# A change to a kernel

A Trainium2 kernel in Tile. Each change is traced through the code before it is run; then its result is given, and at the end why.

## The inputs

From the reference program:

~~~python
D_MODEL = 2048
BATCH = 1
SEQ = 512
DEPTH = 1
N_MIXERS = 4
D_FF = 4 * D_MODEL
NORM_EPS = 1e-6
FNET_GROUPS = 8
FNET_GC = D_MODEL // FNET_GROUPS
CONV_WIDTH = 31
GRID_W = 64
NA_HEADS = 16
NA_HEAD_DIM = D_MODEL // NA_HEADS
NA_WIN_H = 8
NA_WIN_W = 16
NA_QCOLS = 16
NA_KBAND = 2 * NA_WIN_W
S5_GC = 16
S5_GROUPS = D_MODEL // S5_GC
S5_STATE = 64
kernel_name = "hybrid_fnet_conformer_natten_s5_encoder"
~~~

The reference program's inputs, by name, type and shape:

~~~text
x: float32 [1, 512, 2048]
mix_norm: float32 [1, 2048]
fnet_w: float32 [1, 2048, 2048]
fnet_b: float32 [1, 2048]
conv_w_in: float32 [0, 2048, 4096]
conv_b_in: float32 [0, 4096]
conv_w_dw: float32 [0, 31, 2048]
conv_b_dw: float32 [0, 2048]
conv_ln_g: float32 [0, 2048]
conv_ln_b: float32 [0, 2048]
conv_w_out: float32 [0, 2048, 2048]
conv_b_out: float32 [0, 2048]
na_w_qkv: float32 [0, 2048, 6144]
na_q_gain: float32 [0, 128]
na_k_gain: float32 [0, 128]
na_rpb: float32 [0, 16, 15, 31]
na_w_o: float32 [0, 2048, 2048]
s5_w_in: float32 [0, 2048, 2048]
s5_a_re: float32 [0, 2, 128, 64]
s5_a_im: float32 [0, 2, 128, 64]
s5_log_dt: float32 [0, 2, 128]
s5_b_re: float32 [0, 2, 128, 64, 16]
s5_b_im: float32 [0, 2, 128, 64, 16]
s5_c_re: float32 [0, 2, 128, 16, 64]
s5_c_im: float32 [0, 2, 128, 16, 64]
s5_d: float32 [0, 128, 16]
s5_w_glu: float32 [0, 2048, 4096]
mlp_norm: float32 [1, 2048]
mlp_w1: float32 [1, 2048, 8192]
mlp_w2: float32 [1, 8192, 2048]
~~~

## The kernel

This version passes the check below.

~~~python
from contextlib import ExitStack
import numpy as np
import concourse.bass as bass
import concourse.tile as tile
from concourse import mybir
from concourse._compat import with_exitstack
F32 = mybir.dt.float32
F32R = mybir.dt.float32r
AF = mybir.ActivationFunctionType
ALU = mybir.AluOpType
P = 128
S = 512
D = 2048
DFF = 8192
G = 8
GC = D // G
EPS = 1e-6
NP = 258
NQ = 256
NT = P + 2 + P
NF = D // P
ZR = 40
AHEAD = 2
WARM = 10
WL0_AFTER = 11
FOLDS = (4, 5, 6, 7)
LOWS = (9, 9)
START = "zxc"
ADDED = (0, 1, 2)
SUM_AT = 5
HIGH0 = (6, 7)
SPLIT_WX = 11
X_COLS = 3
X_SPLIT = 5
HIGH1 = 2
LOW1 = (3, 3)
RAW_V = (0, 2, 4)
ORDERED = (mybir.EngineType.PE, mybir.EngineType.Activation, mybir.EngineType.DVE, mybir.EngineType.Pool)
NU = 64
RUNS = [(1, 0, 1), (2, 0, 2), (3, 0, 3)] + [(p, 4 * j + p, 4) for j in range(3) for p in range(4)]
RUNS += [(0, 12, 4), (1, 13, 3), (2, 14, 2), (3, 15, 1)]
UNITS2 = [(i, p, q, q == at, q == at + n - 1) for i, (p, at, n) in enumerate(RUNS) for q in range(at, at + n)]
BLK = 7 * 256
T1, T3, B11, T4, T2, B21, B22, B12 = range(8)
U1, U3, U2, U4, A11, A21, A22, A12 = range(8)
PRODUCTS2 = (("P1", 0, 0, A11), ("P2", 0, 1, A21), ("P4", 0, 2, U4), ("P6", 1, 2, U2), ("P7", 1, 0, U3), ("P5", 1, 3, U1), ("P3", 1, 1, A22))
PRODUCTS = (("P1", 0, 0, B11), ("P2", 0, 1, B21), ("P4", 0, 2, T4), ("P6", 1, 2, T2), ("P7", 1, 0, T3), ("P5", 1, 3, T1), ("P3", 1, 1, B22))
ROW_AT = [61, 62, 64, 65, 67, 68, 70, 72, *range(73, 120, 2)]
ASIDE_AT = (106, 110, 114, 118)
ORTHO = 1.0 / float(np.sqrt(S * GC))
_A = np.arange(128)
_B = np.r_[128, 255:128:-1]
_GROUPS = np.arange(G)[:, None] * GC
_COLS = (_GROUPS[:, :, None] + np.stack([_A, _B])[None]).ravel()
_HALF = np.arange(128)
_FIRST = np.r_[_HALF, 128, 256 - _HALF[1:]]
_ORDER = np.r_[_FIRST, S - _FIRST[1:], 256]
_C1 = [("cc", P + 1), ("ss", P - 1)]
_C2 = [("tab", 4 * NT), ("zq", 1), ("sx", 1)]
_C3 = [("ex", G * P)]
def _offsets(parts):
    off, at = {}, 0
    for name, n in parts:
        off[name] = at
        at += n
    return off, at
def _constants():
    c = np.arange(P)
    odd = (c % 2).astype(np.float64)
    cc = np.cos(2 * np.pi * ((c[:, None] * c[None, :]) % GC) / GC)
    cc[0] = 1 - odd
    cc[:, 0] = 1 - odd
    ss = np.sin(2 * np.pi * ((c[:, None] * c[None, :]) % GC) / GC)
    c1 = [cc, odd[:, None], ss[:, 1:]]
    kp = np.r_[_HALF, 128, 0]
    kq = np.r_[128, _HALF[1:]]
    tabs = []
    for t in range(4):
        n = _ORDER.reshape(2, P, 2)[t // 2, :, t % 2, None]
        tabs += [np.cos(2 * np.pi * ((n * kp) % S) / S) * ORTHO, np.sin(2 * np.pi * ((n * kq) % S) / S) * ORTHO]
    zq = np.ones((P, 1))
    zq[0] = 0.0
    sx = np.where((np.arange(P)[:, None] % 16) < G, 1.0, -1.0)
    c2 = [*tabs, zq, sx]
    ex = np.zeros((P, G, P))
    for g in range(G):
        ex[g, g] = odd
        ex[32 + g, g] = odd
    c3 = [ex.reshape(P, G * P)]
    return [np.concatenate(v, 1).astype(np.float32) for v in ([np.eye(P)], c1, c2, c3)]
@with_exitstack
def fnet_mlp_kernel(ctx: ExitStack, tc, xt, xz, g2t, bt, wl, wx, w1, w2, c0, c1, c2, c3, act_d, acc_d, out):
    nc = tc.nc
    small = ctx.enter_context(tc.tile_pool(name="small", bufs=1))
    wraw = ctx.enter_context(tc.tile_pool(name="wraw", bufs=2))
    wspl = ctx.enter_context(tc.tile_pool(name="wspl", bufs=2))
    tmp = ctx.enter_context(tc.tile_pool(name="tmp", bufs=1))
    mix = ctx.enter_context(tc.tile_pool(name="mix", bufs=2))
    ps = ctx.enter_context(tc.tile_pool(name="ps", bufs=8, space=bass.MemoryType.PSUM))
    keep = ctx.enter_context(tc.tile_pool(name="keep", bufs=1))
    def f32(t):
        return t.bitcast(F32)
    def bank():
        return ps.tile([P, 512], F32, name="ps")
    def load_w(src):
        raw = wraw.tile([P, D], F32, name="raw", tag="raw")
        nc.sync.dma_start(out=raw, in_=src)
        return raw
    def w_tiles():
        hi = wspl.tile([P, D], F32R, name="w_hi", tag="w_hi")
        lo = wspl.tile([P, D], F32R, name="w_lo", tag="w_lo")
        return hi, lo
    def split_w(raw, hi=None, lo=None):
        if hi is None:
            hi, lo = w_tiles()
        nc.scalar.copy(out=hi, in_=raw)
        nc.vector.tensor_tensor(out=lo, in0=raw, in1=f32(hi), op=ALU.subtract)
        return hi, lo
    def mm3(out_ps, l_hi, l_lo, r_hi, r_lo, start, stop):
        nc.tensor.matmul(out_ps, l_hi, r_hi, start=start, stop=False)
        nc.tensor.matmul(out_ps, l_hi, r_lo, start=False, stop=False)
        nc.tensor.matmul(out_ps, l_lo, r_hi, start=False, stop=stop)
    def rsqrt(v, r, y, t):
        nc.scalar.activation(out=t, in_=v, func=AF.Sqrt)
        nc.vector.reciprocal(out=y, in_=t)
        nc.vector.tensor_tensor(out=t, in0=y, in1=y, op=ALU.mult)
        nc.vector.tensor_tensor(out=t, in0=t, in1=v, op=ALU.mult)
        nc.vector.tensor_scalar(out=t, in0=t, scalar1=-0.5, scalar2=1.5, op0=ALU.mult, op1=ALU.add)
        nc.vector.tensor_tensor(out=r, in0=y, in1=t, op=ALU.mult)
        return r
    def in_program_order(first):
        info = mybir.DependencyInfo(mybir.DependencyClass.NoSync, mybir.DependencyReason.DATA)
        ahead = {}
        for ins in nc.cur_bb.bb.instructions[first:]:
            if ins.engine in ORDERED:
                if ins.engine in ahead:
                    tc.add_manual_dep(ins, ahead[ins.engine], info, reason="program order")
                ahead[ins.engine] = ins.name
    start = len(nc.cur_bb.bb.instructions)
    warm = small.tile([P, 1], F32, name="warm")
    nc.vector.memset(warm, 1.0)
    nc.scalar.activation(out=warm, in_=warm, func=AF.Sqrt)
    all_ones = small.tile([P, P], F32, name="all_ones")
    nc.vector.memset(all_ones, 1.0)
    idle_ps = bank()
    for _ in range(WARM):
        nc.tensor.matmul(idle_ps[:, :P], all_ones, all_ones, start=True, stop=True)
    sums = tmp.tile([P, D], F32, name="sums", tag="sums")
    c0_sb = small.tile([P, P + NF], F32, name="c0_sb")
    g2_sb = small.tile([P, NF], F32, name="g2_sb")
    b_sb = small.tile([P, NF], F32, name="b_sb")
    blk_a = ctx.enter_context(tc.tile_pool(name="blk_a", bufs=3, side="right"))
    def columns(n):
        t = blk_a.tile([P, 3602], F32R, name="cols", tag="blk_a")
        at = 0
        def take(w):
            nonlocal at
            at += w
            return t[:, at - w:at]
        return take
    take = [columns(i) for i in range(3)]
    p_hi = [take[0](NP) for g in range(G)]
    p_lo = [take[1](NP) for g in range(G)]
    qs = [take[g // 5](NQ) for g in range(15)] + [take[2](NQ)]
    q_hi, q_lo = qs[:G], qs[G:]
    xs = take[0](NP)
    wxs = take[2](D)
    ph = tc.alloc_tile_pool(name="ph", bufs=1, side="right")
    ph2 = tc.alloc_tile_pool(name="ph2", bufs=2, side="right")
    o1, n1 = _offsets(_C1)
    o2, n2 = _offsets(_C2)
    o3, n3 = _offsets(_C3)
    ident, g1_sb = c0_sb[:, :P], c0_sb[:, P:]
    c1_sb = ph.tile([P, n1], F32, name="c1_sb")
    c2_sb = ph.tile([P, n2], F32, name="c2_sb")
    ex_r = ph.tile([P, G * P], F32R, name="ex_r")
    x3 = [keep.tile([P, 3, S], F32, name="x3", tag="x3", bufs=5) for _ in range(5)]
    x1 = [x3[f // 3][:, f % 3] for f in range(NF - 1)] + [keep.tile([P, S], F32, name="x15", tag="x15")]
    xz_sb = ph.tile([P, 2 * S + 2], F32, name="xz_sb")
    z8 = ph.tile([P, S], F32R, name="z8")
    wx_raw = ph.tile([P, 256], F32, name="wx_raw")
    wx_hi = ph.tile([P, 256], F32R, name="wx_hi")
    wx_lo = ph.tile([P, 256], F32R, name="wx_lo")
    early_raw = []
    nc.sync.dma_start(out=c0_sb, in_=c0)
    nc.scalar.dma_start(out=x1[1], in_=xt[P:2 * P, :])
    for what in START:
        if what == "x":
            nc.sync.dma_start(out=x1[0], in_=xt[0:P, :])
        elif what == "z":
            nc.scalar.dma_start(out=xz_sb[0:ZR], in_=xz)
        elif what == "c":
            nc.sync.dma_start(out=c1_sb, in_=c1)
    for f in range(2, NF):
        nc.sync.dma_start(out=x1[f], in_=xt[f * P:(f + 1) * P, :])
        if f == WL0_AFTER:
            early_raw.append(load_w(wl[0]))
    nc.vector.memset(f32(ex_r), 0.0)
    nc.vector.memset(f32(z8), 0.0)
    nc.gpsimd.memset(f32(wxs), 0.0)
    nc.gpsimd.dma_start(out=ex_r[0:ZR], in_=c3[0:ZR, o3["ex"]:o3["ex"] + G * P])
    for t in [*p_hi, *p_lo, xs]:
        nc.gpsimd.memset(f32(t)[:, 257:NP], 0.0)
    nc.sync.dma_start(out=c2_sb, in_=c2)
    nc.sync.dma_start(out=wx_raw, in_=wx.rearrange("r (b c) -> (r b) c", b=8))
    early_raw.append(load_w(wl[1]))
    ccx = c1_sb[:, o1["cc"]:o1["cc"] + P + 1]
    ssx = c1_sb[:, o1["ss"]:o1["ss"] + P - 1]
    tab = c2_sb[:, o2["tab"]:o2["tab"] + 4 * NT]
    zq = c2_sb[:, o2["zq"]:o2["zq"] + 1]
    sx = c2_sb[:, o2["sx"]:o2["sx"] + 1]
    def chunk(v, t):
        return v.rearrange("p (h k q) -> p h q k", h=2, q=2)[:, t // 2, t % 2]
    H = D // 2
    raw = ph.tile([P, G, 4, 256], F32, name="raw")
    ms = ph.tile([P, 4, G], F32, name="ms")
    ones = ph.tile([P, 2], F32, name="ones")
    nc.vector.memset(ones, 1.0)
    nc.vector.memset(ms, 0.0)
    quads = [wspl.tile([P, D], F32, name=f"sq{i}", tag=("w_hi", "w_lo")[i]) for i in range(2)]
    added = [quads[i // 4][:, i % 4 * S:(i % 4 + 1) * S] for i in range(8)]
    def add_squares(g):
        if g in ADDED:
            i = 2 * ADDED.index(g)
            for k in (0, 1):
                if i + k:
                    nc.vector.tensor_tensor(out=added[0], in0=added[0], in1=added[i + k], op=ALU.add)
    def square_sums():
        vp = bank()[:, :8]
        for t in range(4):
            nc.tensor.matmul(vp[:, 2 * t:2 * t + 2], chunk(added[0], t), ones, start=True, stop=True)
        nc.vector.tensor_copy(out=ms[:, :, ADDED[0]], in_=vp.rearrange("p (t k) -> p t k", k=2)[:, :, 0])
    def transposes(g):
        if g in ADDED:
            return None
        tp = [bank(), bank()]
        for i in range(2):
            for t in range(4):
                o = (t % 2) * 256 + i * P
                nc.tensor.transpose(out=tp[t // 2][:, o:o + P], in_=chunk(x1[2 * g + i], t), identity=ident)
        return tp
    def squares(g, tp):
        if g in ADDED:
            i = 2 * ADDED.index(g)
            for k in (0, 1):
                nc.scalar.activation(out=added[i + k], in_=x1[2 * g + k], func=AF.Square)
            return
        for t in range(4):
            v = tp[t // 2][:, t % 2 * 256:t % 2 * 256 + 256]
            nc.scalar.activation(out=v, in_=v, func=AF.Square, accum_out=ms[:, t, g:g + 1])
    def fold_channels(g):
        xa, xb = x1[2 * g], x1[2 * g + 1]
        s = ph2.tile([P, S], F32, name="s", tag="s")
        ee = ph2.tile([P, S], F32, name="ee")
        oo = ph2.tile([P, S], F32, name="oo")
        ga = g1_sb[:, 2 * g:2 * g + 1]
        nc.scalar.mul(out=s, in_=xb, mul=g1_sb[:, 2 * g + 1:2 * g + 2])
        nc.vector.scalar_tensor_tensor(out=oo, in0=xa, scalar=ga, in1=s, op0=ALU.mult, op1=ALU.subtract)
        zeros = zero_rows() if g == 0 else iter([])
        next(zeros, None)
        nc.vector.scalar_tensor_tensor(out=ee, in0=xa, scalar=ga, in1=s, op0=ALU.mult, op1=ALU.add)
        next(zeros, None)
        return ee, oo
    def zero_rows():
        z0, z1 = xz_sb[0:ZR, 0:S], xz_sb[0:ZR, S:2 * S]
        nc.scalar.mul(out=z1, in_=z1, mul=xz_sb[0:ZR, 2 * S + 1:2 * S + 2])
        nc.vector.scalar_tensor_tensor(
            out=z0, in0=z0, scalar=xz_sb[0:ZR, 2 * S:2 * S + 1], in1=z1, op0=ALU.mult, op1=ALU.subtract
        )
        yield
        nc.scalar.copy(out=z8[0:ZR], in_=z0)
        nc.vector.tensor_tensor(out=z8[32:ZR], in0=z0[32:ZR], in1=f32(z8)[32:ZR], op=ALU.subtract)
        yield
    def channel_dft(g, ee, oo):
        banks = [bank(), bank()]
        for t in range(4):
            o = (t % 2) * 256 + P + 1
            nc.tensor.matmul(banks[t // 2][:, o:o + P - 1], chunk(oo, t), ssx, start=True, stop=True)
        yield
        for t in range(4):
            o = (t % 2) * 256
            pb = banks[t // 2]
            nc.tensor.matmul(pb[:, o:o + P + 1], chunk(ee, t), ccx, start=True, stop=False)
            nc.tensor.matmul(pb[:, o:o + P], chunk(z8, t), ex_r[:, g * P:(g + 1) * P], start=False, stop=True)
        yield banks
    def keep_raw(g, banks):
        for h in range(2):
            copy = nc.vector.tensor_copy if h == 0 and g in RAW_V else nc.scalar.copy
            copy(out=raw[:, g, 2 * h:2 * h + 2], in_=banks[h].rearrange("p (t k) -> p t k", t=2))
    def split_wx():
        nc.scalar.copy(out=wx_hi, in_=wx_raw)
        nc.vector.tensor_tensor(out=wx_lo, in0=wx_raw, in1=f32(wx_hi), op=ALU.subtract)
        for o, part in ((0, wx_hi), (32, wx_hi), (64, wx_lo)):
            nc.gpsimd.dma_start(out=wxs[o:o + 2 * G].rearrange("r (b c) -> r b c", b=8), in_=part)
    def scale_tables():
        mv = ph.tile([P, 4], F32, name="mv")
        nc.vector.reduce_sum(out=mv, in_=ms, axis=mybir.AxisListType.X)
        nc.vector.tensor_scalar(out=mv, in0=mv, scalar1=1.0 / D, scalar2=EPS, op0=ALU.mult, op1=ALU.add)
        r1 = rsqrt(mv, *(ph.tile([P, 4], F32, name=f"{v}1") for v in ("r", "y", "t")))
        for t in (1, 0, 2, 3):
            ts = tab[:, t * NT:(t + 1) * NT]
            if t % 3:
                nc.vector.tensor_scalar(out=ts, in0=ts, scalar1=r1[:, t:t + 1], scalar2=None, op0=ALU.mult)
            else:
                nc.scalar.mul(out=ts, in_=ts, mul=r1[:, t:t + 1])
    def parity_products(lhs, lo, width):
        bk = bank()
        outs = bk[:, 0:width], bk[:, width:2 * width]
        for odd in (1, 0):
            for t in (odd, 3 - odd):
                nc.tensor.matmul(outs[odd], lhs(t), tab[:, t * NT + lo:t * NT + lo + width], start=t < 2, stop=t >= 2)
        return outs
    def cos_columns(even, odd, tag="ee"):
        full = ph2.tile([P, NP], F32, name="full", tag=tag)
        nc.vector.tensor_tensor(out=full[:, 0:P], in0=even[:, 0:P], in1=odd[:, 0:P], op=ALU.add)
        nc.vector.tensor_tensor(out=full[:, P + 1:256], in0=even[:, 1:P], in1=odd[:, 1:P], op=ALU.subtract)
        nc.vector.tensor_tensor(
            out=full[:, P:257:P], in0=even[:, P:P + 2], in1=odd[:, P:P + 2], op=ALU.subtract
        )
        return full[:, :257]
    def sin_columns(even, odd):
        full = ph2.tile([P, NP], F32, name="full", tag="oo")
        nc.vector.tensor_tensor(out=full[:, 0:P], in0=odd, in1=even, op=ALU.add)
        nc.vector.tensor_tensor(out=full[:, P:256], in0=odd, in1=even, op=ALU.subtract)
        return full[:, :256]
    def odd_columns(odd_ps):
        odd = ph2.tile([P, P + 2], F32, name="odd", tag="odd", bufs=4)[:, :odd_ps.shape[1]]
        nc.scalar.copy(out=odd, in_=odd_ps)
        return odd
    def position_dft(g):
        cp = parity_products(lambda t: raw[:, g, t, 0:P], 0, P + 2)
        sp = parity_products(lambda t: raw[:, g, t, P:], P + 2, P)
        return cp, sp
    def position_columns(cp, sp):
        c_odd, s_odd = odd_columns(cp[1]), odd_columns(sp[1])
        return cos_columns(cp[0], c_odd), sin_columns(sp[0], s_odd)
    def position_split(g, fp, fq):
        nc.scalar.copy(out=p_hi[g][:, :257], in_=fp)
        nc.scalar.mul(out=q_hi[g], in_=fq, mul=zq)
        nc.vector.tensor_tensor(out=p_lo[g][:, :257], in0=fp, in1=f32(p_hi[g])[:, :257], op=ALU.subtract)
        nc.vector.scalar_tensor_tensor(out=q_lo[g], in0=fq, scalar=zq, in1=f32(q_hi[g]), op0=ALU.mult, op1=ALU.subtract)
    def fold_parts(raw_w, n):
        fw = sums[:, n % 2 * H:(n % 2 + 1) * H]
        nc.vector.tensor_tensor(out=fw, in0=raw_w[:, :H], in1=raw_w[:, H:], op=ALU.add)
        yield
        nc.vector.tensor_tensor(out=raw_w[:, :H], in0=raw_w[:, :H], in1=raw_w[:, H:], op=ALU.subtract)
        yield fw, raw_w[:, :H]
    def fold(f):
        if f < NF:
            return list(fold_parts(load_w(wl[f]), f))[1]
        return None
    def split_high(hi, src, parts=(0, 1)):
        w = src[0].shape[1]
        for i in parts:
            nc.scalar.copy(out=hi[:, i * w:(i + 1) * w], in_=src[i])
    def split_low(src, hi, lo, i):
        w = src[0].shape[1]
        cs = slice(i * w, (i + 1) * w)
        nc.vector.tensor_tensor(out=lo[:, cs], in0=src[i], in1=f32(hi[:, cs]), op=ALU.subtract)
    channels = {}
    pending = {}
    folded = {}
    w_split = {}
    folds = [fold_parts(v, n) for n, v in enumerate(early_raw)]
    def fold_step(i):
        v = next(folds[i // 2])
        if i % 2:
            folded[i // 2] = v
    def fillers(g):
        if g == SPLIT_WX:
            split_wx()
        for i in range(4):
            if g == FOLDS[i]:
                fold_step(i)
        if g == HIGH0[0]:
            w_split[0] = w_tiles()
        for i in range(2):
            if g == HIGH0[i]:
                split_high(w_split[0][0], folded[0], (i,))
        for i in range(2):
            if g == LOWS[i]:
                split_low(folded[0], *w_split[0], i)
    channels[0] = fold_channels(0)
    tps = {0: transposes(0)}
    dft0 = channel_dft(0, *channels.pop(0))
    next(dft0)
    tps[1] = transposes(1)
    for g in range(G):
        if g and g + 1 < G:
            tps[g + 1] = transposes(g + 1)
        if g + 1 < G:
            channels[g + 1] = fold_channels(g + 1)
        squares(g, tps.pop(g))
        if g == G - 1:
            scale_tables()
        if g >= AHEAD:
            keep_raw(g - AHEAD, pending.pop(g - AHEAD))
        add_squares(g)
        if g == SUM_AT and ADDED:
            square_sums()
        *_, pending[g] = dft0 if g == 0 else channel_dft(g, *channels.pop(g))
        fillers(g)
    fillers(8)
    for g in sorted(pending)[:-1]:
        keep_raw(g, pending.pop(g))
    fillers(9)
    banks_f = (bank(), bank())
    def linear_p(f, gs, mp):
        hi, lo = w_split[f]
        for g in gs:
            cs = slice(g * P, (g + 1) * P)
            mm3(mp[:, :NP], hi[:, cs], lo[:, cs], p_hi[g], p_lo[g], g == 0, False)
    def linear_x(f, mp):
        nc.tensor.matmul(mp[:, :NP], wxs[:, f * P:(f + 1) * P], xs, start=False, stop=True)
    def linear_q(f, gs, mq):
        hi, lo = w_split[f]
        for g in gs:
            cs = slice(H + g * P, H + (g + 1) * P)
            mm3(mq[:, :NQ], hi[:, cs], lo[:, cs], q_hi[g], q_lo[g], g == 0, g == G - 1)
    mp, mq = banks_f
    xcol = ph.tile([P, 4, 16, G], F32, name="xcol")
    src = raw[:, :, :, P].rearrange("p g t -> p t g").unsqueeze(2)
    pend = {g: position_dft(g) for g in range(2)}
    cols = {}
    for g in range(G + 1):
        if g < G:
            cols[g] = position_columns(*pend.pop(g))
        if g == 0:
            keep_raw(G - 1, pending.pop(G - 1))
            nc.vector.tensor_copy(out=xcol, in_=src.broadcast_to([P, 4, 16, G]))
        fillers(g + 10)
        if g == HIGH1:
            w_split[1] = w_tiles()
            split_high(w_split[1][0], folded[1], (0,))
        if g == HIGH1 + 1:
            split_high(w_split[1][0], folded[1], (1,))
        for i in range(2):
            if g == LOW1[i]:
                split_low(folded[1], *w_split[1], i)
        if g:
            position_split(g - 1, *cols.pop(g - 1))
        if g == X_COLS:
            full = cos_columns(even, odd_columns(odd), "s")
        if g == X_SPLIT:
            nc.scalar.mul(out=xs[:, :257], in_=full, mul=sx)
            nc.vector.scalar_tensor_tensor(
                out=xs[32:64, :257], in0=full[32:64], scalar=sx[32:64], in1=f32(xs)[32:64, :257], op0=ALU.mult, op1=ALU.subtract
            )
        if g + 2 < G:
            pend[g + 2] = position_dft(g + 2)
        if g == 0:
            even, odd = parity_products(lambda t: xcol[:, t].rearrange("p a b -> p (a b)"), 0, P + 2)
        if g:
            linear_p(0, [g - 1], mp)
            linear_q(0, [g - 1], mq)
        if g == G:
            linear_x(0, mp)
    nc.sync.dma_start(out=g2_sb, in_=g2t)
    nc.sync.dma_start(out=b_sb, in_=bt)
    ph2.release()
    ph.release()
    blk_b = ctx.enter_context(tc.tile_pool(name="blk_b", bufs=5, side="right"))
    def block(i):
        return (blk_a if i % 8 < 3 else blk_b).tile(
            [P, 2 * BLK], F32R, name="blk", tag="blk_a" if i % 8 < 3 else "blk_b"
        )
    total = bank()
    pairs = [None] * 8
    sq = [None] * NF
    def square(f):
        if f % 4 == 0:
            tile4 = mix.tile([P, 4, S], F32, name="sq", tag="mix")
            sq[f:f + 4] = [tile4[:, i] for i in range(4)]
        nc.scalar.activation(out=sq[f], in_=x1[f], func=AF.Square)
    def add_square(f):
        for t in range(4):
            nc.tensor.matmul(
                total[:, 2 * t:2 * t + 2], sq[f][:, t * P:(t + 1) * P], all_ones[:, :2],
                start=f == 0 and t == 0, stop=f == NF - 1 and t == 3, skip_group_check=True,
            )
    def split_pos(f):
        if f % 2 == 0:
            pairs[f // 2] = block(f // 2 + 3)
        o = (B21 if f % 2 else B11) * 256
        hi, lo = (pairs[f // 2][:, k * BLK + o:k * BLK + o + S] for k in range(2))
        nc.scalar.mul(out=hi, in_=x1[f], mul=g2_sb[:, f:f + 1])
        yield
        nc.vector.scalar_tensor_tensor(out=lo, in0=x1[f], scalar=g2_sb[:, f:f + 1], in1=f32(hi), op0=ALU.mult, op1=ALU.subtract)
        yield
    def sub(out, a, b):
        return nc.vector.tensor_tensor(out=out, in0=a, in1=b, op=ALU.subtract)
    def add(out, a, b):
        return nc.vector.tensor_tensor(out=out, in0=a, in1=b, op=ALU.add)
    def combined(t):
        return t[:, :6].rearrange("p (a b) k -> p a (b k)", a=2)[:, :, :S]
    def make_pair(i):
        t = mix.tile([P, 8, 256], F32, name="halves", tag="mix")
        for f in (2 * i, 2 * i + 1):
            to = t[:, B21:B22 + 1] if f % 2 else t[:, B11:B12 + 1:B12 - B11]
            nc.scalar.mul(out=to, in_=x1[f].rearrange("p (t k) -> p t k", t=2), mul=g2_sb[:, f:f + 1])
        sub(t[:, T1:T3 + 1], t[:, B12].unsqueeze(1).broadcast_to([P, 2, 256]), t[:, B11:B22 + 1:B22 - B11])
        sub(t[:, T2], t[:, B11], t[:, T3])
        sub(t[:, T4], t[:, B21], t[:, T2])
        hi, lo = (combined(pairs[i][:, k * BLK:(k + 1) * BLK].rearrange("p (s k) -> p s k", k=256)) for k in range(2))
        yield
        nc.scalar.copy(out=hi, in_=combined(t))
        yield
        sub(lo, combined(t), f32(hi))
        yield
    def evacuate(f, mp, mq):
        bf = b_sb[:, f:f + 1]
        xx = x1[f]
        both = bass.AP(tensor=mp.tensor, offset=mp.offset, ap=[mp.ap[0], (1, 2), (1, 256)])
        xv = xx.rearrange("p (t k) -> p t k", t=2)
        yield nc.vector.scalar_tensor_tensor(out=xv, in0=both, scalar=bf, in1=xv, op0=ALU.add, op1=ALU.add)
        yield nc.vector.tensor_tensor(out=xx[:, 1:256], in0=xx[:, 1:256], in1=mq[:, 1:256], op=ALU.subtract)
        yield nc.vector.tensor_tensor(out=xx[:, 256:511], in0=xx[:, 256:511], in1=mq[:, 1:256], op=ALU.add)
    raws = {}
    quads_of = {}
    def load_unit(n):
        if n < 2 * NU:
            raws[n] = load_w(w1[n] if n < NU else w2[n - NU])
    def high_part(n):
        if 4 <= n < 2 * NU:
            quads_of[n] = [keep.tile([P, 3, S], F32R, name="a_hi", tag="x3", bufs=5)], []
            nc.scalar.copy(out=quads_of[n][0][0], in_=raws[n].rearrange("p (s k) -> p s k", s=4)[:, :3])
    def prepare(n):
        if n >= 2 * NU:
            return
        if n < 4:
            quads_of[n] = split_w(raws.pop(n))
            return
        r = raws.pop(n).rearrange("p (s k) -> p s k", s=4)
        hi, lo = quads_of[n]
        lo.append(keep.tile([P, 3, S], F32R, name="a_lo", tag="x3", bufs=5))
        hi.append(wspl.tile([P, 4, S], F32R, name="b_hi", tag="w_hi"))
        lo.append(wspl.tile([P, 4, S], F32R, name="b_lo", tag="w_lo"))
        outer, inner = slice(0, 4, 3), slice(1, 3)
        sub(lo[0], r[:, :3], f32(hi[0]))
        sub(r[:, 0], r[:, 3], r[:, 0])
        add(r[:, 3], r[:, 3], r[:, 2])
        nc.scalar.copy(out=hi[1][:, outer], in_=r[:, outer])
        add(r[:, 2], r[:, 0], r[:, 2])
        sub(r[:, 1], r[:, 1], r[:, 2])
        nc.scalar.copy(out=hi[1][:, inner], in_=r[:, inner])
        yield
        for part in (outer, inner):
            sub(lo[1][:, part], r[:, part], f32(hi[1])[:, part])
        yield
    def multiply_plain(n, banks):
        hi, lo = quads_of.pop(n)
        for i, parts in enumerate(((0, 1), (3, 2))):
            for v in range(2):
                if n == 0:
                    banks[i, v] = bank()
                for k in range(2):
                    for j, part in enumerate(parts):
                        o = part * S + (2 * k + v) * P
                        b = pairs[2 * n + k]
                        at = (B21 if j else B11) * 256
                        mm3(
                            banks[i, v], hi[:, o:o + P], lo[:, o:o + P], b[:, at:at + S], b[:, BLK + at:BLK + at + S],
                            n == 0 and k == 0 and j == 0, n == 3 and k == 1 and j == 1,
                        )
    def multiply(n, banks, blocks, products, opening, closing):
        hi, lo = quads_of.pop(n)
        for name, part, slot, mov in products:
            if opening:
                banks[name] = bank()
            for v in range(2):
                out_ps = banks[name][:, v * 256:(v + 1) * 256]
                for k, b in enumerate(blocks):
                    cs = slice((2 * k + v) * P, (2 * k + v + 1) * P)
                    w_hi, w_lo = hi[part][:, slot, cs], lo[part][:, slot, cs]
                    m_hi, m_lo = b[:, mov * 256:(mov + 1) * 256], b[:, BLK + mov * 256:BLK + (mov + 1) * 256]
                    first, end = opening and v == 0 and k == 0, closing and v == 1 and k == 1
                    for i, (w, m) in enumerate(((w_hi, m_hi), (w_hi, m_lo), (w_lo, m_hi))):
                        nc.tensor.matmul(
                            out_ps, w, m, start=first and i == 0, stop=end and i == 2, skip_group_check=True
                        )
    def first_copy(banks, act):
        nc.scalar.copy(out=act[:, 0], in_=banks["P1"])
    def gather(banks, act):
        c11, c21, c22, c12 = (act[:, i] for i in range(4))
        add(c12, banks["P6"], c11)
        add(c11, banks["P2"], c11)
        add(c22, banks["P7"], c12)
        add(c21, banks["P4"], c22)
        add(c12, banks["P5"], c12)
        add(c22, banks["P5"], c22)
        add(c12, banks["P3"], c12)
    def gather_plain(banks, act, r2):
        for i in range(2):
            for v in range(2):
                o = v * 256
                to = act[:, 1:3, o:o + 256] if i else act[:, 0:4:3, o:o + 256]
                two = [t.rearrange("p (t k) -> p t k", t=2) for t in (banks[i, v], r2)]
                nc.vector.scalar_tensor_tensor(out=to, in0=two[0], scalar=0.0, in1=two[1], op0=ALU.max, op1=ALU.mult)
    def activate(p, act, r2):
        for h in range(2 if p else 0):
            v = act[:, 2 * h:2 * h + 2].rearrange("p s (t k) -> p (s t) k", t=2)
            rr = r2[:, h * 256:(h + 1) * 256].unsqueeze(1).broadcast_to([P, 4, 256])
            nc.vector.scalar_tensor_tensor(out=v, in0=v, scalar=0.0, in1=rr, op0=ALU.max, op1=ALU.mult)
        nc.scalar.activation(out=act, in_=act, func=AF.Square)
        for v in range(2):
            to = act_d[2 * p + v].rearrange("q (s k) -> q s k", s=4)
            nc.scalar.dma_start(out=to, in_=act[:, :, v * 256:(v + 1) * 256])
    folded[2] = fold(2)
    for f in range(NF):
        if f:
            mp, mq = bank(), bank()
            gs = range(G)
            linear_p(f, gs, mp)
            linear_x(f, mp)
            linear_q(f, gs, mq)
        if f > 1:
            add_square(f - 2)
        n = f + 2
        if n < NF:
            w_split[n] = w_tiles()
            split_high(w_split[n][0], folded[n])
        if f == NF - 1:
            list(prepare(0))
        ev = evacuate(f, mp, mq)
        for i in range(2):
            next(ev)
            if n < NF:
                split_low(folded[n], *w_split[n], i)
        for _ in ev:
            pass
        pos = split_pos(f) if f < 10 else iter([])
        next(pos, None)
        square(f)
        p, h, v = f // 4, f % 4 // 2, f % 2
        to = out[p].rearrange("q (s v k) -> q s v k", s=4, v=2)[:, :, v]
        nc.sync.dma_start(out=to[:, 1:3] if h else to[:, 0:4:3], in_=x1[f].rearrange("q (t k) -> q t k", t=2))
        if f + 3 < NF:
            folded[f + 3] = fold(f + 3)
        next(pos, None)
        if f == NF - 3:
            load_unit(0)
            load_unit(1)
    add_square(NF - 2)
    add_square(NF - 1)
    load_unit(2)
    def norm_scale():
        v, r, y, t = (small.tile([P, 4], F32, name=f"n{i}") for i in range(4))
        nc.vector.tensor_scalar(
            out=v, in0=total[:, 0:8:2], scalar1=1.0 / D, scalar2=EPS, op0=ALU.mult, op1=ALU.add
        )
        rsqrt(v, r, y, t)
        wide = sums[:, :S]
        nc.scalar.copy(out=wide.rearrange("p (t k) -> p t k", t=4), in_=r.unsqueeze(2).broadcast_to([P, 4, P]))
        yield
        across = bank()
        for i in range(4):
            cs = slice(i * P, (i + 1) * P)
            nc.tensor.matmul(across[:, cs], wide[:, cs], ident, start=True, stop=True)
        r2 = keep.tile([P, S], F32, name="r2")
        nc.scalar.copy(out=r2, in_=across)
        yield r2
    rows = {}
    mixed = [None] * 32
    def load_row(k):
        rows[k] = tmp.tile([P, 8, 256], F32, name="row", tag="sums")
        nc.sync.dma_start(out=rows[k][:, A11:], in_=act_d[k].rearrange("q (s k) -> q s k", s=4))
    def make_row(k):
        t = rows.pop(k)
        sub(t[:, U1:U3 + 1], t[:, A12].unsqueeze(1).broadcast_to([P, 2, 256]), t[:, A11:A22 + 1:2])
        sub(t[:, U2], t[:, A11], t[:, U3])
        sub(t[:, U4], t[:, A21], t[:, U2])
        mixed[k] = block(k + 11)
        hi, lo = (mixed[k][:, i * BLK:(i + 1) * BLK] for i in range(2))
        src = t[:, :A12].rearrange("p s k -> p (s k)")
        nc.scalar.copy(out=hi, in_=src)
        yield
        sub(lo, src, f32(hi))
        yield
    KEPT = (("P1", "P4", "P7", "P6"), ("P2", "P5", "P3"))
    def parts_of(p):
        yield acc_d[p][:, :4 * S]
        yield acc_d[p][:, 4 * S:]
    def put_aside(p, banks, anew):
        tiles = [mix.tile([P, 4, S], F32, name="aside", tag="mix") for _ in KEPT]
        for at, (name, *_) in enumerate(PRODUCTS2):
            if at == 4:
                yield
            for t, names in zip(tiles, KEPT):
                if name in names:
                    nc.scalar.copy(out=t[:, names.index(name)], in_=banks[name])
        for t, names, to in zip(tiles, KEPT, parts_of(p)):
            src = t[:, :len(names)].rearrange("p s k -> p (s k)")
            if anew:
                nc.gpsimd.dma_start(out=to, in_=src)
            else:
                nc.gpsimd.dma_start(out=to, in_=src, accum_op=ALU.add)
        yield
    def load_aside(p):
        tiles = [mix.tile([P, 4, S], F32, name="aside", tag="mix") for _ in KEPT]
        for t, names, src in zip(tiles, KEPT, parts_of(p)):
            nc.sync.dma_start(out=t[:, :len(names)].rearrange("p s k -> p (s k)"), in_=src)
        return tiles
    def add_out(p, t, pieces=((0, 4),)):
        for a, b in pieces:
            src = t[:, a:b].rearrange("p s k -> p (s k)")
            nc.gpsimd.dma_start(out=out[p][:, a * S:b * S], in_=src, accum_op=ALU.add)
    def gather_aside(p, tiles):
        (c11, c21, c22, c12), (b2, b5, b3) = ([t[:, i] for i in range(len(names))] for t, names in zip(tiles, KEPT))
        add(c12, c12, c11)
        add(c11, c11, b2)
        add(c22, c22, c12)
        add(c21, c21, c22)
        add(c12, c12, b5)
        add(c22, c22, b5)
        add(c12, c12, b3)
        add_out(p, tiles[0])
    banks, act = {}, None
    done = None
    norm = norm_scale()
    makes = {ROW_AT[k]: k for k in range(32)}
    asides = {}
    aside = iter([])
    for n in range(2 * NU):
        p, u = divmod(n, 4)
        if n:
            load_unit(n + 2)
        unit = prepare(n + 1)
        next(unit, None)
        if n >= NU:
            i, p, q, opening, closing = UNITS2[n - NU]
            final = i >= len(RUNS) - 4
            multiply(n, banks, mixed[2 * q:2 * q + 2], PRODUCTS2, opening, closing)
        else:
            opening, closing, final = u == 0, u == 3, p > 0
            if p:
                multiply(n, banks, pairs[2 * u:2 * u + 2], PRODUCTS, opening, closing)
            else:
                multiply_plain(n, banks)
        row = make_row(makes[n]) if n in makes else iter([])
        next(row, None)
        next(unit, None)
        next(row, None)
        next(aside, None)
        if n + 1 == ROW_AT[0]:
            load_row(0)
        if n in makes and makes[n] < 31:
            load_row(makes[n] + 1)
        if closing and final:
            act = mix.tile([P, 4, S], F32, name="act", tag="mix")
            first_copy(banks, act)
        high_part(n + 2)
        if n < 2:
            for f in ((10, 11), (12, 13, 14, 15))[n]:
                list(split_pos(f))
        if n == 0:
            next(norm)
        if n == 1:
            r2 = next(norm)
        if n < 4:
            for _ in zip(make_pair(2 * n), make_pair(2 * n + 1)):
                pass
        if n <= NU and u == 0 and done:
            activate(*done, r2)
            done = None
        if closing and n < NU:
            if p:
                gather(banks, act)
            else:
                act = mix.tile([P, 4, S], F32, name="act", tag="mix")
                gather_plain(banks, act, r2)
            done = p, act
        elif closing and final:
            gather(banks, act)
            add_out(p, act, ((0, 2), (2, 3), (3, 4)) if n == 2 * NU - 1 else ((0, 4),))
        elif closing:
            aside = put_aside(p, dict(banks), i < 4)
            next(aside)
        if n in ASIDE_AT:
            asides[n + 2] = ASIDE_AT.index(n), load_aside(ASIDE_AT.index(n))
        if n in asides:
            gather_aside(*asides.pop(n))
    in_program_order(start)
def _quads(w):
    q = w.reshape(4, 2, 2, P, 16, 2, 2, P).transpose(4, 0, 3, 5, 2, 1, 6, 7)
    q = np.stack([q[:, :, :, 0, 0], q[:, :, :, 0, 1], q[:, :, :, 1, 1], q[:, :, :, 1, 0]], 3)
    return q.reshape(NU, P, D)
def _quads2(w):
    q = w.reshape(16, 2, 2, P, 4, 2, 2, P).transpose(0, 4, 3, 5, 1, 2, 6, 7)
    q = np.stack([q[:, :, :, 0, 0], q[:, :, :, 0, 1], q[:, :, :, 1, 1], q[:, :, :, 1, 0]], 3)
    return q.reshape(16, 4, P, D)[[u[2] for u in UNITS2], [u[1] for u in UNITS2]]
def assemble(res):
    c = res.reshape(4, P, 4, 2, 256)
    full = np.empty((S, D), np.float32)
    rows = np.stack([np.stack([c[:, :, 0], c[:, :, 3]], 3), np.stack([c[:, :, 1], c[:, :, 2]], 3)], 1)
    full[np.ix_(_ORDER, _COLS)] = rows.transpose(0, 1, 3, 2, 4, 5).reshape(D, S).T
    return full
def kernel(**inputs):
    import concourse.bacc as bacc
    from concourse.bass_utils import run_bass_kernel_spmd
    x = np.asarray(inputs["x"])[0]
    wf = np.asarray(inputs["fnet_w"])[0][:, _COLS]
    w1 = np.asarray(inputs["mlp_w1"])[0][_COLS]
    w2 = np.asarray(inputs["mlp_w2"])[0][:, _COLS]
    g1 = np.asarray(inputs["mix_norm"])[0]
    xt = x.T[:, _ORDER]
    wf4 = wf.reshape(G, GC, NF, P)
    c0, c1, c2, c3 = _constants()
    xz = np.zeros((ZR, 2 * S + 2), x.dtype)
    for o in (0, 32):
        xz[o:o + G] = np.concatenate([xt[0::GC], xt[128::GC], g1[0::GC, None], g1[128::GC, None]], 1)
    arrays = {
        "xt": xt[_COLS],
        "xz": xz,
        "g2t": np.asarray(inputs["mlp_norm"])[0][_COLS].reshape(NF, P).T,
        "bt": np.asarray(inputs["fnet_b"])[0][_COLS].reshape(NF, P).T,
        "wl": np.stack([wf4[:, _A], wf4[:, _B]]).transpose(3, 2, 0, 1, 4).reshape(NF, P, D),
        "wx": np.concatenate([wf[0::GC], wf[128::GC]]),
        "w1": _quads(w1),
        "w2": _quads2(w2),
        "c0": np.concatenate([c0, g1[_COLS].reshape(NF, P).T], 1),
        "c1": c1,
        "c2": c2,
        "c3": c3,
    }
    arrays = {f"in_{k}": np.ascontiguousarray(v) for k, v in arrays.items()}
    nc = bacc.Bacc("TRN2", target_bir_lowering=False, num_devices=1, dynamic_dma_scratch_size=4096)
    args = [
        nc.dram_tensor(k, v.shape, mybir.dt.from_np(v.dtype), kind="ExternalInput").ap()
        for k, v in arrays.items()
    ]
    args.append(nc.dram_tensor("act_d", (32, P, D // 2), F32).ap())
    args.append(nc.dram_tensor("acc_d", (4, P, 7 * S), F32).ap())
    args.append(nc.dram_tensor("out_0", (4, P, D), F32, kind="ExternalOutput").ap())
    with tile.TileContext(nc) as tc:
        fnet_mlp_kernel(tc, *args)
    res = run_bass_kernel_spmd(nc, [arrays], core_ids=[0]).results[0]["out_0"]
    return assemble(res)[None]
~~~

## The check

Each version is built for the chip and then run in the instruction-level simulator with its race detector on. The run must end, and the outputs must be finite and agree with the reference within bounds. A version can fail by a data race, a semaphore race, a deadlock, NaN or inf, wrong values, a read of memory that it has not written, or a refusal by the build. The simulator fills memory that was never written with NaN and refuses most reads of bytes that still belong to an earlier tile. Tile gives a tile its slot at its first write; tiles of one tag take their slots in the order in which the code first writes them, while other ready work may be reordered; a deadlock over slots is found when the kernel is built.

## Change 1, to the kernel above

~~~diff
--- before.py
+++ after.py
@@ -640,8 +640,6 @@
         if f == NF - 3:
             load_unit(0)
             load_unit(1)
-    add_square(NF - 2)
-    add_square(NF - 1)
     load_unit(2)
     def norm_scale():
         v, r, y, t = (small.tile([P, 4], F32, name=f"n{i}") for i in range(4))
@@ -656,6 +654,7 @@
         for i in range(4):
             cs = slice(i * P, (i + 1) * P)
             nc.tensor.matmul(across[:, cs], wide[:, cs], ident, start=True, stop=True)
+        yield
         r2 = keep.tile([P, S], F32, name="r2")
         nc.scalar.copy(out=r2, in_=across)
         yield r2
@@ -732,10 +731,15 @@
             multiply(n, banks, mixed[2 * q:2 * q + 2], PRODUCTS2, opening, closing)
         else:
             opening, closing, final = u == 0, u == 3, p > 0
+            if n == 2:
+                next(norm)
             if p:
                 multiply(n, banks, pairs[2 * u:2 * u + 2], PRODUCTS, opening, closing)
             else:
                 multiply_plain(n, banks)
+            if n == 0:
+                add_square(NF - 2)
+                add_square(NF - 1)
         row = make_row(makes[n]) if n in makes else iter([])
         next(row, None)
         next(unit, None)
@@ -748,17 +752,18 @@
         if closing and final:
             act = mix.tile([P, 4, S], F32, name="act", tag="mix")
             first_copy(banks, act)
-        high_part(n + 2)
         if n < 2:
             for f in ((10, 11), (12, 13, 14, 15))[n]:
                 list(split_pos(f))
-        if n == 0:
+        if n == 1:
             next(norm)
-        if n == 1:
+        if n in (0, 1, 2, 4):
+            first = 2 * min(n, 3)
+            for _ in zip(make_pair(first), make_pair(first + 1)):
+                pass
+        high_part(n + 2)
+        if n == 2:
             r2 = next(norm)
-        if n < 4:
-            for _ in zip(make_pair(2 * n), make_pair(2 * n + 1)):
-                pass
         if n <= NU and u == 0 and done:
             activate(*done, r2)
             done = None
~~~

### Trace

1. The hunks, in order.
   - Hunk 1 removes `add_square(NF - 2)` and `add_square(NF - 1)` ahead of `load_unit(2)`. It touches PSUM tile `total` and `sq[14]`, `sq[15]` (pool `mix`, tag "mix").
   - Hunk 2 adds a bare `yield` in `norm_scale` between the `across` matmuls and `r2`.
   - Hunk 3 adds `next(norm)` before the multiply at n == 2, and puts the two `add_square` calls after `multiply_plain(0)`.
   - Hunk 4 moves the first `next(norm)` from n = 0 to n = 1 and `r2 = next(norm)` to n = 2. It runs the `make_pair` pairs at n = 0, 1, 2, 4 instead of 0, 1, 2, 3, and moves `high_part(n + 2)` behind them. It touches tags "mix" (2 slots), "x3" (5 slots) and the `pairs` blocks.

2. Does the generator still give each `next` the right value? It now has three yields. At n = 1 it runs `v`, `rsqrt` and `wide`. At n = 2, before `multiply_plain(2)`, it runs the four `across` matmuls. Later in n = 2 it runs `r2` and returns it. The first users are `gather_plain(banks, act, r2)` at n = 3 and `activate(*done, r2)` at n = 4. The name is bound in time.

3. Is `total` complete when it is read? Its last matmul (f = 15, t = 3, stop) now follows `multiply_plain(0)`, and the read `in0=total[:, 0:8:2]` is traced at n = 1. The RAW edge is therefore on the right writes. Only the first matmul into `total` has start true. The four `multiply_plain` tiles are separate `bank()` tiles, so their start flags clear bits in other banks; the Trainium skill page on PSUM limits the clear to the bank holding the output. This closes.

4. PSUM slots: `total` is 1, plain banks are 4 and `across` is 1, which makes 6 of 8. At n = 4 `PRODUCTS` opens 7 tiles. The plain banks are last read by `gather_plain` at n = 3 and `across` by the `r2` copy at n = 2. Both reads stand earlier in program order, so no wait points forward.

5. `wide` is `sums[:, :S]`. The fold of f = 14 used that half and was consumed at f = 12. The next tile of tag "sums" is `load_row(0)` at n = 60. The later use of `wide` at n = 2 closes.

6. Does `make_pair` overwrite something a plain multiply still needs? `split_pos` writes slots 2 and 3 (even f) and 5 and 6 (odd f). `combined` covers slots 0, 1, 3 and 4, so slot 3 is overwritten. `multiply_plain(n)` reads `pairs[2n]` and `pairs[2n+1]`. With `first = 2 * min(n, 3)` the calls are n = 0: pairs 0,1; n = 1: 2,3; n = 2: 4,5; n = 4: 6,7. Each follows its plain multiply. The first transformed use of pairs 6 and 7 is `multiply(7)`. The contents are right.

7. Are x1[12..15] still alive at n = 4? The x3 slots hold x1[0-2], [3-5], [6-8], [9-11], [12-14].
   - `high_part(4)` at n = 2 can take the first, whose last readers are `make_pair(0)` and `make_pair(1)`.
   - a_lo(4) at n = 3 takes the second, last read by `make_pair(2)`.
   - `high_part(5)` at n = 3 takes the third, last read by `make_pair(4)` at n = 2.
   - a_lo(5) at n = 4 takes the fourth, last read by `make_pair(5)` at n = 2.
   - `high_part(6)` at n = 4 can take the slot of x1[12-14] or the slot of a_hi(4), and now stands after `make_pair(6)` and `make_pair(7)`.

   No wait points forward here, and x1[15] has its own tag.

8. Tag "mix", `bufs=2`, at n = 0. The f = 8 and f = 12 square tiles hold the slots. The `make_pair(0)` tile takes the f = 8 slot, last read by `add_square(11)`. The `make_pair(1)` tile takes the f = 12 slot, last read by `add_square(15)`, which now stands after `multiply_plain(0)` but before these tiles. The multiply needs unit 0 and pairs 0 and 1, all prepared before. This closes. At n = 1 and n = 2 the two preceding `halves` tiles are finished, so both slots free up.

9. Tag "mix" at n = 3. No `make_pair` runs. `closing and n < NU` with p = 0 gives `act = mix.tile(...)`, first written by `gather_plain` on Vector, and `done = p, act`. One slot belongs to this act tile. Its remaining readers are in `activate`: the Scalar Square and two `nc.scalar.dma_start` per call.

10. Tag "mix" at n = 4. Which comes first, `make_pair` or `activate`? The printed order is `if n in (0, 1, 2, 4):` with `zip(make_pair(first), make_pair(first + 1))`, then `high_part(n + 2)`, then `if n <= NU and u == 0 and done: activate(*done, r2)`. So the pair tiles are written before the act tile is finished.
    - The `make_pair(6)` tile is first written by `nc.scalar.mul(out=to, ...)` and takes the other slot, left by n = 2.
    - `zip` stops `make_pair(6)` at its first `yield`, before `nc.scalar.copy(out=hi, in_=combined(t))`, and starts `make_pair(7)`.
    - The `make_pair(7)` tile is a third live tile of the tag; its first write is again a `nc.scalar.mul`.

11. Can either holder release before that write?
    - The tile of `make_pair(6)` is released only after its Scalar copy and the Vector `sub(lo, combined(t), f32(hi))`. Both are traced after the first `mul` of `make_pair(7)`.
    - The act tile is released only after the Scalar Square and the act_d DMAs, traced later still.

12. Could the scheduler lift one of those readers ahead? `in_program_order(start)` chains every instruction of `ORDERED`, which includes `mybir.EngineType.Activation`, to its predecessor on the engine. The copy for `make_pair(6)` and the Square of `activate` must therefore follow the `mul` of `make_pair(7)`. That `mul` waits for a slot that only they can free: a closed cycle on Scalar, independent of timing.

13. Did the earlier order have this cycle? There pairs 6 and 7 were made at n = 3, before `act` was first written, so at most two tiles were live and `act` waited only on finished work. Moving the pair to n = 4 while `activate` stays behind it creates the third tile.

14. Weighing. The norm chain, PSUM, the x3 slots and the block contents all close. The single fault is the three live "mix" tiles over two slots at n = 4, certain on every schedule given the program-order edges. It is met while slots are assigned, before any value is computed. The forecast is a slot deadlock found at build.

Verdict before the run: it deadlocks (chance of passing: 3 in 100).

### Result

The version deadlocked.

~~~text
DeadlockException: Deadlock detected!
Tile halves_2269 (needed by I-2270, InstActivation from kernel.py::500) is waiting for a slot of tag 'mix' of pool 'mix' (bufs=2); all of that tag's slots are held by act_2153, halves_2263.
Tile raw_2384 (needed by I-2385, InstDMACopy from kernel.py::107) is waiting for a slot of tag 'raw' (without tag= or offset=, a tile's tag is its name) of pool 'wraw' (bufs=2); all of that tag's slots are held by raw_2158, raw_2284.
If the tiles on a line above must be live at the same time, raise bufs= for their tag or give some of them another tag.
  line 839, in kernel: with tile.TileContext(nc) as tc:
~~~

## Trying a fix

Steps 10 to 12 found this fault. `halves_2269` is the `make_pair(7)` tile; `halves_2263` is that of `make_pair(6)` and `act_2153` is `done`, together filling tag 'mix' (bufs=2). The `raw_2384` line is likely a consequence. `activate` must precede both pairs at n == 4.

~~~diff
--- before.py
+++ after.py
@@ -758,4 +758,7 @@
         if n == 1:
             next(norm)
+        if n <= NU and u == 0 and done:
+            activate(*done, r2)
+            done = None
         if n in (0, 1, 2, 4):
             first = 2 * min(n, 3)
@@ -765,7 +768,4 @@
         if n == 2:
             r2 = next(norm)
-        if n <= NU and u == 0 and done:
-            activate(*done, r2)
-            done = None
         if closing and n < NU:
             if p:
~~~

At n == 4 the Square and the two act_d DMAs now come before both pair tiles. `make_pair(6)` takes the free slot and `make_pair(7)` waits only on earlier work. `r2` is bound since n == 2. From n == 8 on, `activate` also precedes `high_part`, but they share no tile. No tile or space is added. A second fault hidden in the moved norm or x3 order is the remaining risk; the recount finds none, so a pass is likely. Chance of passing: 92 in 100.

The patched version passed the check.

The pass confirms that the slot cycle at n == 4 is gone and that no second fault shows; the patched version was not run on a chip. The patch cures the fault for the check and keeps every hunk, but the `make_pair(7)` tile may now wait for the `act_d` DMAs. "must precede both pairs" is too strong: `activate` need only precede the first `mul` of `make_pair(7)`, or `make_pair(6)` could be run to its end before that `mul`.

## Why change 1 failed

The deciding rule comes from the message and the code: a tag has as many slots as `bufs`, each held until the last access of its tile, read or write, and `in_program_order(start)` keeps Activation instructions in traced order. A first write must therefore not wait for a reader traced after it on that engine. The original kernel was protected because it made pairs 6 and 7 at n = 3, before `act` was first written.

On a chip. The build stops while the instructions are being ordered, so no program exists and nothing reaches a chip.

The trace in hindsight. Steps 9 to 12 decided it, and they hold: `act` live across n = 4, the two tiles interleaved by `zip`, and the Activation chain. In step 7 both slots named for `high_part(6)` close: the last readers of x1[12-14] are in `make_pair(6)` and `make_pair(7)`, those of a_hi(4) in `multiply(4)`, and all are traced before it. The pass of the patched version, which keeps the moved `norm` and `add_square` calls, supports the closures of steps 2 to 6 for the simulator.

To carry over. When a block that writes tiles of a tag is moved past the first write or the last reader of another tile of that tag, count the tiles live at each first write against `bufs`. Where they exceed it, check that some slot can be freed by readers that do not themselves wait for that write, as readers traced later on its engine do where the engine is held in program order. Generators interleaved by `zip` add to the count, since their tiles are live together.
